# Linear-attention stage: moving the decayed-query product from the Vector engine to GpSimd, with new waits before the factor buffers are rewritten

A Trainium2 kernel in raw Bass, reviewed for correctness before it was run.

## The reference

~~~python
import jax
import jax.numpy as jnp
from jax import lax
import numpy as np
D_MODEL = 1024
BATCH = 1
SEQ = 128
DEPTH = 1
DEC_BATCH = 1
DEC_SEQ = 1024
PAST_LEN = 128
GRID_W = 64
MIX_W = D_MODEL
GLA_WIDTH = 512
GLA_HEADS = 4
GLA_DK = 64
GLA_DV = 128
GLA_LORA = 16
GLA_GATE_NORM = 16.0
GLA_CHUNK = 64
SWA_WIDTH = 512
SWA_HEAD_DIM = 64
SWA_HEADS = 8
SWA_KV_HEADS = 2
SWA_GROUP = 4
WINDOW = 128
ATTN_BLOCK = 128
ROPE_BASE = 10000.0
N_EXPERTS = 64
TOP_K = 8
N_EXPERT_GROUPS = 8
TOPK_GROUPS = 4
EXPERT_FF = 128
SHARED_FF = 256
ROUTED_SCALE = 2.5
EPS = 1e-6
IN_SIZES = (256, 256, 512, 512, 32, 512, 128, 128)
IN_COLS = 2336
kernel_name = "hybrid_gla_swa_moe_diffusion_step"
def rms_norm(x, g):
    xf = x.astype(jnp.float32)
    y = xf * lax.rsqrt(jnp.mean(xf * xf, axis=-1, keepdims=True) + EPS)
    return (y * g.astype(jnp.float32)).astype(x.dtype)
def adaln_params(cond, w_ada, b_ada):
    mod = jax.nn.silu(cond) @ w_ada + b_ada
    return [m[:, None, :] for m in jnp.split(mod, 6, axis=-1)]
def modulate(xn, shift, scale):
    return xn * (1 + scale) + shift
def split_cols(h):
    offs = np.cumsum(IN_SIZES)[:-1].tolist()
    return jnp.split(h, offs, axis=-1)
def axial_rope(x):
    t = x.shape[1]
    rows = t // GRID_W
    row = jnp.repeat(jnp.arange(rows), GRID_W)
    col = jnp.tile(jnp.arange(GRID_W), rows)
    half = SWA_HEAD_DIM // 2
    quarter = half // 2
    inv_freq = ROPE_BASE ** (-jnp.arange(quarter, dtype=jnp.float32) / quarter)
    def rot(xa, pos):
        ang = pos.astype(jnp.float32)[:, None] * inv_freq[None, :]
        cos = jnp.cos(ang)[None, :, None, :]
        sin = jnp.sin(ang)[None, :, None, :]
        x1, x2 = xa[..., :quarter], xa[..., quarter:]
        return jnp.concatenate([x1 * cos - x2 * sin, x1 * sin + x2 * cos], axis=-1)
    xf = x.astype(jnp.float32)
    out = jnp.concatenate([rot(xf[..., :half], row), rot(xf[..., half:], col)], axis=-1)
    return out.astype(x.dtype)
def sink_softmax(scores, sink, mask=None):
    if mask is not None:
        scores = jnp.where(mask, scores, -jnp.inf)
    m = jnp.maximum(jnp.max(scores, axis=-1, keepdims=True), sink)
    p = jnp.exp(scores - m)
    return p / (jnp.sum(p, axis=-1, keepdims=True) + jnp.exp(sink - m))
def gla_chunked(q, k, v, log_a, s0):
    b, t, h, dk = q.shape
    dv = v.shape[-1]
    n = t // GLA_CHUNK
    def to_chunks(z):
        return z.astype(jnp.float32).reshape(b, n, GLA_CHUNK, h, z.shape[-1]).transpose(1, 0, 3, 2, 4)
    causal = jnp.tril(jnp.ones((GLA_CHUNK, GLA_CHUNK), dtype=bool))
    def step(s, inp):
        qc, kc, vc, ac = inp
        cum = jnp.cumsum(ac, axis=2)
        o_inter = jnp.einsum('bhtk,bhkv->bhtv', qc * jnp.exp(cum), s)
        diff = cum[:, :, :, None, :] - cum[:, :, None, :, :]
        decay = jnp.exp(jnp.where(causal[None, None, :, :, None], diff, -jnp.inf))
        att = jnp.einsum('bhtk,bhsk,bhtsk->bhts', qc, kc, decay)
        o_intra = jnp.einsum('bhts,bhsv->bhtv', att, vc)
        last = cum[:, :, -1:, :]
        s_new = jnp.exp(last[:, :, 0, :, None]) * s + jnp.einsum(
            'bhsk,bhsv->bhkv', kc * jnp.exp(last - cum), vc)
        return s_new, o_inter + o_intra
    s_fin, o = lax.scan(step, s0.astype(jnp.float32),
                        (to_chunks(q), to_chunks(k), to_chunks(v), to_chunks(log_a)))
    o = o.transpose(1, 0, 3, 2, 4).reshape(b, t, h, dv)
    return o, s_fin
def gla_branch(q, k, v, g, lora, s0_f, s0_b, wa_f, ba_f, wa_b, ba_b, norm_g):
    b, t, _ = q.shape
    q = q.reshape(b, t, GLA_HEADS, GLA_DK) * (GLA_DK ** -0.5)
    k = k.reshape(b, t, GLA_HEADS, GLA_DK)
    v = v.reshape(b, t, GLA_HEADS, GLA_DV)
    lora_f, lora_b = jnp.split(lora, 2, axis=-1)
    def log_gate(z, wa, ba):
        pre = (z @ wa + ba).astype(jnp.float32)
        return (jax.nn.log_sigmoid(pre) / GLA_GATE_NORM).reshape(b, t, GLA_HEADS, GLA_DK)
    la_f = log_gate(lora_f, wa_f, ba_f)
    la_b = log_gate(lora_b, wa_b, ba_b)
    o_f, s_f = gla_chunked(q, k, v, la_f, s0_f)
    flip = lambda z: jnp.flip(z, axis=1)
    o_b, s_b = gla_chunked(flip(q), flip(k), flip(v), flip(la_b), s0_b)
    o = rms_norm(o_f + flip(o_b), norm_g)
    gate = jax.nn.silu(g.reshape(b, t, GLA_HEADS, GLA_DV).astype(jnp.float32))
    out = (o * gate).reshape(b, t, GLA_WIDTH).astype(g.dtype)
    return out, s_f.astype(v.dtype), s_b.astype(v.dtype)
def context_attention(q, k, v, sink):
    b, t = q.shape[:2]
    nb = t // ATTN_BLOCK
    qb = q.reshape(b, nb, ATTN_BLOCK, SWA_KV_HEADS, SWA_GROUP, SWA_HEAD_DIM).transpose(1, 0, 2, 3, 4, 5)
    sink_b = sink.astype(jnp.float32).reshape(SWA_KV_HEADS, SWA_GROUP)[None, :, :, None, None]
    scale = SWA_HEAD_DIM ** -0.5
    def one_block(qi):
        s = jnp.einsum('bqkgd,bskd->bkgqs', qi, k, preferred_element_type=jnp.float32) * scale
        p = sink_softmax(s, sink_b)
        return jnp.einsum('bkgqs,bskd->bqkgd', p.astype(v.dtype), v)
    o = lax.map(one_block, qb)
    return o.transpose(1, 0, 2, 3, 4, 5).reshape(b, t, SWA_WIDTH)
def latent_attention(q, k, v, k_ctx, v_ctx, sink):
    b, t = q.shape[:2]
    nb = t // ATTN_BLOCK
    lc = k_ctx.shape[1]
    qb = q.reshape(b, nb, ATTN_BLOCK, SWA_KV_HEADS, SWA_GROUP, SWA_HEAD_DIM)
    pad = ((0, 0), (ATTN_BLOCK, ATTN_BLOCK), (0, 0), (0, 0))
    kb = jnp.pad(k, pad).reshape(b, nb + 2, ATTN_BLOCK, SWA_KV_HEADS, SWA_HEAD_DIM)
    vb = jnp.pad(v, pad).reshape(b, nb + 2, ATTN_BLOCK, SWA_KV_HEADS, SWA_HEAD_DIM)
    kwin = jnp.concatenate([kb[:, :-2], kb[:, 1:-1], kb[:, 2:]], axis=2)
    vwin = jnp.concatenate([vb[:, :-2], vb[:, 1:-1], vb[:, 2:]], axis=2)
    blk = jnp.arange(nb)
    t_abs = blk[:, None] * ATTN_BLOCK + jnp.arange(ATTN_BLOCK)[None, :]
    s_abs = blk[:, None] * ATTN_BLOCK - ATTN_BLOCK + jnp.arange(3 * ATTN_BLOCK)[None, :]
    band = ((jnp.abs(t_abs[:, :, None] - s_abs[:, None, :]) <= WINDOW)
            & (s_abs[:, None, :] >= 0) & (s_abs[:, None, :] < t))
    mask = jnp.concatenate([jnp.ones((nb, ATTN_BLOCK, lc), dtype=bool), band], axis=-1)
    mask = mask[None, :, None, None, :, :]
    scale = SWA_HEAD_DIM ** -0.5
    s_ctx = jnp.einsum('bnqkgd,bskd->bnkgqs', qb, k_ctx, preferred_element_type=jnp.float32)
    s_band = jnp.einsum('bnqkgd,bnskd->bnkgqs', qb, kwin, preferred_element_type=jnp.float32)
    scores = jnp.concatenate([s_ctx, s_band], axis=-1) * scale
    sink_b = sink.astype(jnp.float32).reshape(SWA_KV_HEADS, SWA_GROUP)[None, None, :, :, None, None]
    p = sink_softmax(scores, sink_b, mask).astype(v.dtype)
    o = (jnp.einsum('bnkgqs,bskd->bnqkgd', p[..., :lc], v_ctx)
         + jnp.einsum('bnkgqs,bnskd->bnqkgd', p[..., lc:], vwin))
    return o.reshape(b, t, SWA_WIDTH)
def moe(x, router_w, router_bias, wg, wu, wd, swg, swu, swd):
    b, t, d = x.shape
    xt = x.reshape(b * t, d)
    scores = jax.nn.sigmoid((xt @ router_w).astype(jnp.float32))
    sel = scores + router_bias.astype(jnp.float32)
    grouped = sel.reshape(b * t, N_EXPERT_GROUPS, N_EXPERTS // N_EXPERT_GROUPS)
    group_score = jnp.sum(lax.top_k(grouped, 2)[0], axis=-1)
    _, top_groups = lax.top_k(group_score, TOPK_GROUPS)
    gmask = jnp.any(top_groups[..., None] == jnp.arange(N_EXPERT_GROUPS), axis=-2)
    emask = jnp.repeat(gmask, N_EXPERTS // N_EXPERT_GROUPS, axis=-1)
    _, idx = lax.top_k(jnp.where(emask, sel, -jnp.inf), TOP_K)
    w = jnp.take_along_axis(scores, idx, axis=-1)
    w = w / jnp.sum(w, axis=-1, keepdims=True) * ROUTED_SCALE
    gates = jnp.sum((idx[..., None] == jnp.arange(N_EXPERTS)).astype(jnp.float32) * w[..., None], axis=-2)
    h = jax.nn.silu(jnp.einsum('td,edf->tef', xt, wg)) * jnp.einsum('td,edf->tef', xt, wu)
    routed = jnp.einsum('tef,efd->td', h * gates[..., None].astype(h.dtype), wd)
    shared = (jax.nn.silu(xt @ swg) * (xt @ swu)) @ swd
    return (routed + shared).reshape(b, t, d)
def setup_inputs(seed: int = 0) -> dict:
    key = jax.random.key(seed)
    ks = jax.random.split(key, 32)
    L, D = DEPTH, D_MODEL
    def nrm(k, shape, scale):
        return jax.random.normal(k, shape, jnp.float32) * scale
    return {
        "x_prompt": nrm(ks[0], (BATCH, SEQ, D), 1.0),
        "x_sample": nrm(ks[1], (DEC_BATCH, DEC_SEQ, D), 1.0),
        "c": nrm(ks[2], (DEC_BATCH, D), 1.0),
        "cache_swa_k": nrm(ks[3], (DEC_BATCH, L, PAST_LEN, SWA_KV_HEADS, SWA_HEAD_DIM), 1.0),
        "cache_swa_v": nrm(ks[4], (DEC_BATCH, L, PAST_LEN, SWA_KV_HEADS, SWA_HEAD_DIM), 1.0),
        "state_gla_fwd": nrm(ks[5], (DEC_BATCH, L, GLA_HEADS, GLA_DK, GLA_DV), 0.5),
        "state_gla_bwd": nrm(ks[6], (DEC_BATCH, L, GLA_HEADS, GLA_DK, GLA_DV), 0.5),
        "c_ctx": nrm(ks[7], (D,), 1.0),
        "w_ada": nrm(ks[8], (L, D, 6 * D), 0.5 * D ** -0.5),
        "b_ada": nrm(ks[9], (L, 6 * D), 0.02),
        "norm_attn_g": 1.0 + nrm(ks[10], (L, D), 0.05),
        "norm_ffn_g": 1.0 + nrm(ks[11], (L, D), 0.05),
        "w_in": nrm(ks[12], (L, D, IN_COLS), D ** -0.5),
        "gla_wa_f": nrm(ks[13], (L, GLA_LORA, GLA_HEADS * GLA_DK), GLA_LORA ** -0.5),
        "gla_ba_f": nrm(ks[14], (L, GLA_HEADS * GLA_DK), 0.1),
        "gla_wa_b": nrm(ks[15], (L, GLA_LORA, GLA_HEADS * GLA_DK), GLA_LORA ** -0.5),
        "gla_ba_b": nrm(ks[16], (L, GLA_HEADS * GLA_DK), 0.1),
        "gla_norm_g": 1.0 + nrm(ks[17], (L, GLA_DV), 0.05),
        "swa_sink": nrm(ks[18], (L, SWA_HEADS), 0.5),
        "w_out": nrm(ks[19], (L, MIX_W, D), MIX_W ** -0.5),
        "router_w": nrm(ks[20], (L, D, N_EXPERTS), D ** -0.5),
        "router_bias": nrm(ks[21], (L, N_EXPERTS), 0.01),
        "exp_w_gate": nrm(ks[22], (L, N_EXPERTS, D, EXPERT_FF), D ** -0.5),
        "exp_w_up": nrm(ks[23], (L, N_EXPERTS, D, EXPERT_FF), D ** -0.5),
        "exp_w_down": nrm(ks[24], (L, N_EXPERTS, EXPERT_FF, D), EXPERT_FF ** -0.5),
        "sh_w_gate": nrm(ks[25], (L, D, SHARED_FF), D ** -0.5),
        "sh_w_up": nrm(ks[26], (L, D, SHARED_FF), D ** -0.5),
        "sh_w_down": nrm(ks[27], (L, SHARED_FF, D), SHARED_FF ** -0.5),
        "final_norm_g": 1.0 + nrm(ks[28], (D,), 0.05),
    }
def reference(x_prompt, x_sample, c, cache_swa_k, cache_swa_v, state_gla_fwd, state_gla_bwd,
              c_ctx, w_ada, b_ada, norm_attn_g, norm_ffn_g, w_in, gla_wa_f, gla_ba_f,
              gla_wa_b, gla_ba_b, gla_norm_g, swa_sink, w_out, router_w, router_bias,
              exp_w_gate, exp_w_up, exp_w_down, sh_w_gate, sh_w_up, sh_w_down, final_norm_g):
    xc = x_prompt
    xl = x_sample
    new_k, new_v, new_sf, new_sb = [], [], [], []
    for l in range(DEPTH):
        gla_p = (gla_wa_f[l], gla_ba_f[l], gla_wa_b[l], gla_ba_b[l], gla_norm_g[l])
        moe_p = (router_w[l], router_bias[l], exp_w_gate[l], exp_w_up[l], exp_w_down[l],
                 sh_w_gate[l], sh_w_up[l], sh_w_down[l])
        b, t, _ = xc.shape
        sh1, sc1, g1, sh2, sc2, g2 = adaln_params(c_ctx[None, :], w_ada[l], b_ada[l])
        h = modulate(rms_norm(xc, norm_attn_g[l]), sh1, sc1)
        q_g, k_g, v_g, g_g, lora, q_s, k_s, v_s = split_cols(h @ w_in[l])
        s_zero = jnp.zeros((b, GLA_HEADS, GLA_DK, GLA_DV), jnp.float32)
        gla_out, s_f, s_b = gla_branch(q_g, k_g, v_g, g_g, lora, s_zero, s_zero, *gla_p)
        kc = k_s.reshape(b, t, SWA_KV_HEADS, SWA_HEAD_DIM)
        vc = v_s.reshape(b, t, SWA_KV_HEADS, SWA_HEAD_DIM)
        attn_out = context_attention(q_s.reshape(b, t, SWA_HEADS, SWA_HEAD_DIM), kc, vc, swa_sink[l])
        xc = xc + g1 * (jnp.concatenate([gla_out, attn_out], axis=-1) @ w_out[l])
        xc = xc + g2 * moe(modulate(rms_norm(xc, norm_ffn_g[l]), sh2, sc2), *moe_p)
        new_k.append(kc)
        new_v.append(vc)
        new_sf.append(s_f)
        new_sb.append(s_b)
        b, t, _ = xl.shape
        sh1, sc1, g1, sh2, sc2, g2 = adaln_params(c, w_ada[l], b_ada[l])
        h = modulate(rms_norm(xl, norm_attn_g[l]), sh1, sc1)
        q_g, k_g, v_g, g_g, lora, q_s, k_s, v_s = split_cols(h @ w_in[l])
        gla_out, _, _ = gla_branch(q_g, k_g, v_g, g_g, lora,
                                   state_gla_fwd[:, l], state_gla_bwd[:, l], *gla_p)
        ql = axial_rope(q_s.reshape(b, t, SWA_HEADS, SWA_HEAD_DIM))
        kl = axial_rope(k_s.reshape(b, t, SWA_KV_HEADS, SWA_HEAD_DIM))
        vl = v_s.reshape(b, t, SWA_KV_HEADS, SWA_HEAD_DIM)
        attn_out = latent_attention(ql, kl, vl, cache_swa_k[:, l], cache_swa_v[:, l], swa_sink[l])
        xl = xl + g1 * (jnp.concatenate([gla_out, attn_out], axis=-1) @ w_out[l])
        xl = xl + g2 * moe(modulate(rms_norm(xl, norm_ffn_g[l]), sh2, sc2), *moe_p)
    y_prompt = rms_norm(xc, final_norm_g)
    y_sample = rms_norm(xl, final_norm_g)
    new_cache_swa_k = jnp.stack(new_k, axis=1)
    new_cache_swa_v = jnp.stack(new_v, axis=1)
    new_state_gla_fwd = jnp.stack(new_sf, axis=1)
    new_state_gla_bwd = jnp.stack(new_sb, axis=1)
    return (y_prompt, y_sample, new_cache_swa_k, new_cache_swa_v, new_state_gla_fwd, new_state_gla_bwd)
_drawn_inputs = setup_inputs
def setup_inputs(seed=0):
    import zlib
    import numpy as np
    out = dict(_drawn_inputs(seed))
    spreads = {}
    factors = {'state_gla_fwd': 8.0, 'state_gla_bwd': 8.0, 'gla_norm_g': 2.678, 'swa_sink': 8.0}
    for name, (base, spread) in spreads.items():
        noise = np.random.default_rng([zlib.crc32(name.encode()), seed]).standard_normal(out[name].shape)
        drawn = base * np.exp(spread * noise) if base else spread * noise
        out[name] = jnp.asarray(drawn.astype(out[name].dtype))
    for name, factor in factors.items():
        out[name] = (out[name] * factor).astype(out[name].dtype)
    return out
~~~

## The kernel before

This version passed the check below.

Parts that the change does not touch are left out, as marked.

~~~python
from contextlib import ExitStack
import concourse.bass as bass
from concourse import mybir
F32 = mybir.dt.float32
BF16 = mybir.dt.bfloat16
I32 = mybir.dt.int32
ALU = mybir.AluOpType
ACT = mybir.ActivationFunctionType
AX = mybir.AxisListType
P = 128
D = 1024
KD = D // P
NT = 9
T = NT * P
EPS = 1e-6
HEADS = 4
DK, DV = 64, 128
FF = 128
FS = 256
NE = 64
TOPK = 8
C_QK, C_VG, C_GG, C_LORA, C_QS, C_KV = (0, 512), (512, 512), (1024, 512), (1536, 32), (1568, 512), (2080, 256)
V_CTX, V_C, V_NA, V_NF, V_BADA, V_BAF, V_BAB, V_ROWS = 0, 8, 16, 24, 32, 80, 82, 84
def cond_of(t):
    return 0 if t == 0 else 1
def project(nc, dram, keep):
    with ExitStack() as ctx:
        def sb(name, shape, dt=F32):
            return ctx.enter_context(nc.sbuf_tensor(name, shape, dt))
        def sem(name):
            return nc.alloc_semaphore(name)
        RING = 3
# ... lines 33 to 37 left out
        NX = 3
# ... lines 39 to 45 left out
        psA = ctx.enter_context(nc.psum_tensor("psA", [P, 512], F32))
        psT = ctx.enter_context(nc.psum_tensor("psT", [P, 2, D], F32))
        NB = 3
        psP = ctx.enter_context(nc.psum_tensor("psP", [P, NB, 512], F32))
# ... lines 50 to 81 left out
        def dest(kind, m, t):
            if kind == "qk":
                return keep["qkT"][:, m, t * 384:(t + 1) * 384]
            if kind == "lora":
                return keep["loraT"][:, t * 384:(t + 1) * 384]
# ... lines 87 to 124 left out
        def _(pe):
# ... lines 126 to 152 left out
            TURNED_BEFORE = {0: range(5), 1: (5, 6), 2: (7, 8)}
# ... lines 154 to 279 left out
def linear_attention(nc, dram, keep):
    with ExitStack() as ctx:
        def sb(name, shape, dt=F32):
            return ctx.enter_context(nc.sbuf_tensor(name, shape, dt))
        def ps(name, shape):
            return ctx.enter_context(nc.psum_tensor(name, shape, F32))
        def sem(name):
            return nc.alloc_semaphore(name)
        G = 3
        W = G * P
        NG = NT // G
        UNITS = [(g, m) for g in range(NG) for m in range(4)]
        NU = len(UNITS)
        CAP = 80.0 * 16.0
# ... lines 294 to 303 left out
        cum = sb("cum", [P, 2, W])
        fac = [sb(f"fac{i}", [P, 7, W]) for i in range(2)]
        (F64, F32L, F16, FQD, FKD, FQI, FKS) = range(7)
        pr = [sb(f"pr{i}", [P, 4, W]) for i in range(2)]
        kz = [sb(f"kz{i}", [P, 3, W]) for i in range(4)]
        ksT = [sb(f"ksT{i}", [P, W]) for i in range(2)]
        ks = [sb(f"ks{i}", [P, G, P]) for i in range(2)]
        qi12 = sb("qi", [P, 2, T])
        qi = [qi12[:, 0, :], qi12[:, 1, :], keep["qkT"][:, 0, :], keep["qkT"][:, 1, :]]
        elast = sb("elast", [P, 4, NT])
        AT = [sb(f"AT{m}", [P, G, 2, P]) for m in range(4)]
        S = sb("S", [P, 4, NT, P])
# ... lines 316 to 328 left out
        pre_done, pre_read, soft_done, la_done, cum_done, dif_done = (
            sem("pre_done"), sem("pre_read"), sem("soft_done"), sem("la_done"), sem("cum_done"), sem("dif_done"))
        nba_done, key_done, qi_done = sem("nba_done"), sem("key_done"), sem("qi_done")
        act_step, dve_step = sem("gla_act_step"), sem("gla_dve_step")
        fac_done, prod_done = sem("fac_done"), sem("prod_done")
        score_done, kst_done, at_done, ks_done = sem("score_done"), sem("kst_done"), sem("at_done"), sem("ks_done")
        delta_done, s_done, pv_done, intra_done = sem("delta_done"), sem("s_done"), sem("pv_done"), sem("intra_done")
# ... lines 336 to 339 left out
            v = ap.rearrange("p (n h b) -> p n h b", h=2, b=b)
            return v[:, :, 0, :], v[:, :, 1, :]
        def sides(ap, b, m):
            lo, hi = halves(ap, b)
            return (hi, lo) if m < 2 else (lo, hi)
        block = ctx.enter_context(nc.Block())
        @block.sync
        def _(sp):
            sp.wait_ge(zeroed, 1)
            for strip in range(4):
                sp.dma_start(wab[32 * strip:32 * strip + 16, 0:256], dram["gla_wa_f"]).then_inc(const_in, 16)
                sp.dma_start(wab[32 * strip + 16:32 * strip + 32, 256:512], dram["gla_wa_b"]).then_inc(const_in, 16)
            sp.dma_start(mask[:], dram["gla_mask"]).then_inc(const_in, 16)
            sp.dma_start(normg[:], dram["gla_norm_g"].to_broadcast([P, P])).then_inc(const_in, 16)
            sp.dma_start(S0[:, 0:2, :], dram["state_f"].rearrange("(m p) v -> p m v", p=P)).then_inc(const_in, 16)
            sp.dma_start(S0[:, 2:4, :], dram["state_b"].rearrange("(m p) v -> p m v", p=P)).then_inc(const_in, 16)
            sp.wait_ge(s_done, 4)
            sp.dma_start(dram["new_f"].rearrange("(m p) v -> p m v", p=P), S[:, 0:2, 0, :]).then_inc(state_out, 16)
            sp.dma_start(dram["new_b"].rearrange("(m p) v -> p m v", p=P), S[:, 2:4, 0, :]).then_inc(state_out, 16)
            sp.wait_ge(state_out, 32)
        @block.tensor
        def _(pe):
            def pre(u):
                g, m = UNITS[u]
                if u >= 1:
                    pe.wait_ge(pre_read, u)
                else:
                    pe.wait_ge(const_in, 192)
                pe.matmul(ps_pre[:, 0:W], wab[:, m * P:(m + 1) * P], keep["loraT"][:, g * W:(g + 1) * W],
                          start=True, stop=True).then_inc(pre_done, 1)
            def scores(u):
                g, m = UNITS[u]
                b = u % 2
                pe.wait_ge(prod_done, u + 1)
                if u >= 2:
                    pe.wait_ge(at_done, u - 1)
                z = kz[m]
                heads = (slice(0, DK), slice(DK, 2 * DK))
                for i in range(G):
                    tile = slice(i * P, (i + 1) * P)
                    outs = [sides(ps_a[b][:, h, tile], 16, m) for h in range(2)]
                    for h, rows in enumerate(heads):
                        pe.matmul(outs[h][1], z[rows, 0, tile], sides(pr[b][rows, 3, tile], 16, m)[1], start=True, stop=True)
                    for h, rows in enumerate(heads):
                        pe.matmul(outs[h][0], z[rows, 1, tile], sides(pr[b][rows, 3, tile], 16, m)[0], start=True, stop=False)
                    for h, rows in enumerate(heads):
                        pe.matmul(outs[h][0], z[rows, 2, tile], sides(pr[b][rows, 2, tile], 16, m)[0], start=False, stop=True)
                for lv, size in ((1, 32), (0, 64)):
                    for i in range(G):
                        tile = slice(i * P, (i + 1) * P)
                        for n in range(P // (2 * size)):
                            lo = slice(2 * size * n, 2 * size * n + size)
                            hi = slice(2 * size * n + size, 2 * size * (n + 1))
                            q, k = (hi, lo) if m < 2 else (lo, hi)
                            for h, rows in enumerate(heads):
                                w = pr[b][rows, lv, tile]
                                last = pe.matmul(ps_a[b][:, h, tile][k, q], w[:, k], w[:, q], start=True, stop=True)
                last.then_inc(score_done, 1)
            def turn_keys(u):
                b = u % 2
                pe.wait_ge(key_done, u + 1)
                if u >= 1:
                    pe.wait_ge(ks_done, u)
                for i in range(G):
                    last = pe.transpose(ps_t[:, i * P:(i + 1) * P], ksT[b][:, i * P:(i + 1) * P], keep["ident"][:])
                last.then_inc(kst_done, 1)
            def delta(u):
                g, m = UNITS[u]
                pe.wait_ge(ks_done, u + 1)
                if u >= 1:
                    pe.wait_ge(s_done, u)
                for i in range(G):
                    for h in range(2):
                        head = 2 * (m % 2) + h
                        last = pe.matmul(ps_d[DK * h:DK * h + DK, i * P:(i + 1) * P], ks[u % 2][:, i, DK * h:DK * h + DK],
                                         keep["vg"][:, g * G + i, head * DV:(head + 1) * DV], start=True, stop=True)
                last.then_inc(delta_done, 1)
            def intra(g):
                pe.wait_ge(at_done, 4 * g + 4)
                for i in range(G):
                    t = g * G + i
                    if t >= 1:
                        pe.wait_ge(intra_done, t)
                    for head in range(HEADS):
                        for d in range(2):
                            last = pe.matmul(ps_o[:, head * DV:(head + 1) * DV], AT[2 * d + head // 2][:, i, head % 2, :],
                                             keep["vg"][:, t, head * DV:(head + 1) * DV], start=(d == 0), stop=(d == 1))
                    last.then_inc(pv_done, 1)
            pre(0)
            pre(1)
            pre(2)
            for u in range(NU + 1):
                if u < NU:
                    scores(u)
                    turn_keys(u)
                if u + 3 < NU:
                    pre(u + 3)
                if u >= 1:
                    delta(u - 1)
                    if UNITS[u - 1][1] == 3:
                        intra(UNITS[u - 1][0])
            for n, t in enumerate(range(1, NT)):
                pe.wait_ge(rec_done, 29)
                pe.wait_ge(qi_done, NU)
                if n >= 2:
                    pe.wait_ge(osum_done, n - 1)
                for half in range(2):
                    for d in range(2):
                        m = 2 * d + half
                        edge = t == (1, NT - 1)[d]
                        for h in range(2):
                            rows = slice(DK * h, DK * h + DK)
                            st = S0[rows, m, :] if edge else S[rows, m, t + (-1, 1)[d], :]
                            last = pe.matmul(ps_i[n % 2][:, h, half, :], qi[m][rows, t * P:(t + 1) * P], st,
                                             start=(d == 0), stop=(d == 1))
                last.then_inc(inter_done, 1)
        @block.scalar
        def _(act):
            nc.scalar.preload_act_table_set("natural_log_exp_and_others")
            steps = [0]
            def step(ins):
                steps[0] += 1
                ins.then_inc(act_step, 1)
                act.wait_ge(act_step, steps[0])
            def soft(u):
                g, m = UNITS[u]
                b = u % 2
                act.wait_ge(pre_done, u + 1)
                if u >= 2:
                    act.wait_ge(la_done, u - 1)
                if u == 0:
                    act.wait_ge(nba_done, 1)
                step(act.activation(lg[b][:], ps_pre[:, 0:W], ACT.Abs, bias=keep["vcol"][:, V_BAF + m:V_BAF + m + 1]))
                act.activation(ng[b][:], ps_pre[:, 0:W], ACT.Relu, scale=-1.0, bias=nba[:, m:m + 1]).then_inc(pre_read, 1)
                step(act.activation(lg[b][:], lg[b][:], ACT.Exp, scale=-1.0))
                act.activation(lg[b][:], lg[b][:], ACT.Ln, bias=1.0).then_inc(soft_done, 1)
            def factors(u):
                g, m = UNITS[u]
                b = u % 2
                act.wait_ge(dif_done, u + 1)
                c = 1.0 / 16.0
                step(act.activation(fac[b][:, FQD, :], fac[b][:, FKD, :], ACT.Exp, scale=c))
                act.activation(fac[b][:, FKD, :], fac[b][:, FKD, :], ACT.Exp, scale=-c)
                for f, size in ((F32L, 32), (F16, 16)):
                    fq, fk = sides(fac[b][:, f, :], size, m)
                    act.activation(fq, fq, ACT.Exp, scale=c)
                    act.activation(fk, fk, ACT.Exp, scale=-c)
                cq, ck = sides(cum[:, b, :], 64, m)
                fq, fk = sides(fac[b][:, F64, :], 64, m)
                for i in range(G):
                    act.activation(fq[:, i, :], cq[:, i, :], ACT.Exp, scale=c, bias=off[:, b, 0, i:i + 1])
                    act.activation(fk[:, i, :], ck[:, i, :], ACT.Exp, scale=-c, bias=off[:, b, 1, i:i + 1])
                whole, part, sign = (FQI, FKS, -c) if m < 2 else (FKS, FQI, c)
                act.activation(fac[b][:, whole, :], cum[:, b, :], ACT.Exp, scale=-sign)
                for i in range(G):
                    tile = slice(i * P, (i + 1) * P)
                    act.activation(fac[b][:, part, tile], cum[:, b, tile], ACT.Exp, scale=sign, bias=off[:, b, 2, i:i + 1])
                act.activation(elast[:, m, g * G:(g + 1) * G], off[:, b, 2, :], ACT.Exp).then_inc(fac_done, 1)
            def move_keys(u):
                act.wait_ge(kst_done, u + 1)
                if u >= 2:
                    act.wait_ge(delta_done, u - 1)
                act.activation(ks[u % 2][:].rearrange("p i k -> p (i k)"), ps_t[:, 0:W], ACT.Copy).then_inc(ks_done, 1)
            soft(0)
            soft(1)
            factors(0)
            soft(2)
            factors(1)
            for u in range(NU + 1):
                if u >= 1:
                    move_keys(u - 1)
                    if u + 2 < NU:
                        soft(u + 2)
                if u + 2 < NU:
                    factors(u + 2)
            act.wait_ge(pv_done, NT)
            for t in range(NT):
                src = keep["vg"][:, t, :] if t == 0 else osum[t % 2]
                act.wait_ge(intra_done if t == 0 else osum_done, 1 if t == 0 else t)
                for head in range(HEADS):
                    step(act.activation(sq[:, head * DV:(head + 1) * DV], src[:, head * DV:(head + 1) * DV], ACT.Square,
                                        accum_out=ms[:, t, head:head + 1]))
                step(act.activation(lnm[:, t, :], ms[:, t, :], ACT.Ln, scale=1.0 / DV, bias=keep["eps"][:]))
                act.activation(rs[:, t, :], lnm[:, t, :], ACT.Exp, scale=-0.5).then_inc(rs_done, 1)
        @block.gpsimd
        def _(pool):
            pool.memset(wab[:], 0.0).then_inc(zeroed, 1)
            for i in range(4):
                pool.memset(kz[i][:], 0.0).then_inc(zeroed, 1)
            pool.wait_ge(zeroed, 5)
            for u, (g, m) in enumerate(UNITS):
                b = u % 2
                q = keep["qkT"][:, m % 2, g * W:(g + 1) * W]
                k = keep["qkT"][:, 2 + m % 2, g * W:(g + 1) * W]
                z = kz[m]
                pool.wait_ge(fac_done, u + 1)
                if u >= 2:
                    pool.wait_ge(score_done, u - 1)
                for lv, f, size in ((0, F64, 64), (1, F32L, 32)):
                    for src, wq in ((q, 0), (k, 1)):
                        pool.tensor_tensor(sides(pr[b][:, lv, :], size, m)[wq], sides(src, size, m)[wq],
                                           sides(fac[b][:, f, :], size, m)[wq], ALU.mult)
                pool.tensor_tensor(sides(pr[b][:, 2, :], 16, m)[0], sides(q, 16, m)[0], sides(fac[b][:, F16, :], 16, m)[0], ALU.mult)
                pool.tensor_tensor(pr[b][:, 3, :], q, fac[b][:, FQD, :], ALU.mult)
                pool.tensor_tensor(sides(z[:, 0, :], 16, m)[1], sides(k, 16, m)[1], sides(fac[b][:, FKD, :], 16, m)[1], ALU.mult)
                pool.tensor_tensor(sides(z[:, 1, :], 16, m)[0], sides(k, 16, m)[0], sides(fac[b][:, FKD, :], 16, m)[0], ALU.mult)
                pool.tensor_tensor(sides(z[:, 2, :], 16, m)[1], sides(k, 16, m)[1], sides(fac[b][:, F16, :], 16, m)[1], ALU.mult).then_inc(prod_done, 1)
            for t in range(NT):
                g3 = keep["gg"][:, t, :].rearrange("p (h v) -> p h v", h=HEADS)
                pool.tensor_tensor(g3, g3, normg[:].unsqueeze(1).to_broadcast([P, HEADS, DV]), ALU.mult).then_inc(gate_done, 1)
        @block.vector
        def _(dve):
            steps = [0]
            def step(ins):
                steps[0] += 1
                ins.then_inc(dve_step, 1)
                dve.wait_ge(dve_step, steps[0])
            dve.memset(restart[:], 1.0).then_inc(dve_step, 1)
            steps[0] = 1
            dve.wait_ge(dve_step, 1)
            step(dve.memset(restart[:].rearrange("p (n b) -> p n b", b=P)[:, :, 0:1], 0.0))
            for m in range(3):
                dve.memset(AT[m][:], 0.0)
            step(dve.memset(AT[3][:], 0.0))
            def cumulate(u):
                g, m = UNITS[u]
                b = u % 2
                dve.wait_ge(soft_done, u + 1)
                dve.scalar_tensor_tensor(out=la[:], in0=ng[b][:], scalar=-1.0, in1=lg[b][:],
                                         op0=ALU.mult, op1=ALU.subtract).then_inc(la_done, 1)
                dve.wait_ge(la_done, u + 1)
                if u >= 2:
                    dve.wait_ge(prod_done, u - 1)
                c = cum[:, b, :]
                c3 = c.rearrange("p (n b) -> p n b", b=P)
                if m < 2:
                    dve.tensor_tensor_scan(c, restart[:], la[:], 0.0, ALU.mult, ALU.add).then_inc(cum_done, 1)
                    end = c3[:, :, P - 1]
                else:
                    step(dve.tensor_tensor_scan(tmp[:], restart[:], la[:], 0.0, ALU.mult, ALU.add))
                    dve.tensor_tensor(c, la[:], tmp[:], ALU.subtract).then_inc(cum_done, 1)
                    end = tmp[:].rearrange("p (n b) -> p n b", b=P)[:, :, P - 1]
                dve.wait_ge(cum_done, u + 1)
                for f, size in ((FKD, 8), (F32L, 32), (F16, 16)):
                    n = 2 * size
                    cv = c.rearrange("p (n b) -> p n b", b=n)
                    at = size - 1 if m < 2 else size
                    last = dve.tensor_tensor(fac[b][:, f, :].rearrange("p (n b) -> p n b", b=n), cv,
                                             cv[:, :, at:at + 1].to_broadcast([P, W // n, n]), ALU.subtract)
                middle = c3[:, :, 63 if m < 2 else 64]
                dve.tensor_scalar(off[:, b, 0, :], middle, -1.0 / 16.0, None, ALU.mult)
                dve.tensor_scalar(off[:, b, 1, :], middle, 1.0 / 16.0, None, ALU.mult)
                step(dve.tensor_scalar(off[:, b, 2, :], end, 1.0 / 16.0, None, ALU.mult))
                dve.tensor_scalar(fac[b][:, FKD, :], fac[b][:, FKD, :], CAP, -CAP, ALU.min, ALU.max).then_inc(dif_done, 1)
            def decayed_keys(u):
                g, m = UNITS[u]
                b = u % 2
                dve.wait_ge(fac_done, u + 1)
                if u >= 2:
                    dve.wait_ge(kst_done, u - 1)
                dve.tensor_tensor(ksT[b][:], keep["qkT"][:, 2 + m % 2, g * W:(g + 1) * W], fac[b][:, FKS, :],
                                  ALU.mult).then_inc(key_done, 1)
            def decayed_queries(u):
                g, m = UNITS[u]
                dve.wait_ge(prod_done, u + 1)
                q = keep["qkT"][:, m % 2, g * W:(g + 1) * W]
                dve.tensor_tensor(qi[m][:, g * W:(g + 1) * W], q, fac[u % 2][:, FQI, :], ALU.mult).then_inc(qi_done, 1)
            def keep_scores(u):
                g, m = UNITS[u]
                dve.wait_ge(score_done, u + 1)
                if u >= 4:
                    dve.wait_ge(pv_done, G * g)
                sel = mask[:, m // 2, :].unsqueeze(1).to_broadcast([P, 2, P])
                for i in range(G):
                    last = dve.copy_predicated(AT[m][:, i, :, :], sel, ps_a[u % 2][:, :, i * P:(i + 1) * P])
                last.then_inc(at_done, 1)
            def keep_delta(u):
                g, m = UNITS[u]
                dve.wait_ge(delta_done, u + 1)
                dve.tensor_copy(S[:, m, g * G:(g + 1) * G, :],
                                ps_d[:, 0:W].rearrange("p (i v) -> p i v", i=G)).then_inc(s_done, 1)
            def keep_intra(g):
                for i in range(G):
                    t = g * G + i
                    dve.wait_ge(pv_done, t + 1)
                    dve.tensor_copy(keep["vg"][:, t, :], ps_o[:]).then_inc(intra_done, 1)
            dve.tensor_scalar(nba[:], keep["vcol"][:, V_BAF:V_BAF + 4], -1.0, None, ALU.mult).then_inc(nba_done, 1)
            dve.wait_ge(const_in, 192)
            cumulate(0)
            cumulate(1)
            decayed_keys(0)
            for u in range(NU + 1):
                if u < NU:
                    decayed_queries(u)
                if u + 2 < NU:
                    cumulate(u + 2)
                if u + 1 < NU:
                    decayed_keys(u + 1)
                if u >= 1:
                    keep_delta(u - 1)
                    if UNITS[u - 1][1] == 3:
                        keep_intra(UNITS[u - 1][0])
                if u < NU:
                    keep_scores(u)
            dve.wait_ge(s_done, NU)
            done = 0
            for n in range(7):
                for m in range(4):
                    t = 1 + n if m < 2 else NT - 1 - n
                    before = S0[:, m, :] if n == 0 else S[:, m, t + (-1 if m < 2 else 1), :]
                    if n:
                        dve.wait_ge(rec_done, done - 3)
                    dve.scalar_tensor_tensor(out=S[:, m, t, :], in0=before, scalar=elast[:, m, t:t + 1], in1=S[:, m, t, :],
                                             op0=ALU.mult, op1=ALU.add).then_inc(rec_done, 1)
                    done += 1
            dve.wait_ge(rec_done, done)
            dve.memset(tmp[:, 0:1], 0.0).then_inc(rec_done, 1)
            def finish(t):
                src = keep["vg"][:, t, :] if t == 0 else osum[t % 2]
                s3 = src.rearrange("p (h v) -> p h v", h=HEADS)
                dve.wait_ge(rs_done, t + 1)
                step(dve.tensor_tensor(s3, s3, rs[:, t, :].unsqueeze(2).to_broadcast([P, HEADS, DV]), ALU.mult))
                dve.wait_ge(gate_done, t + 1)
                dve.tensor_tensor(keep["gg"][:, t, :], src, keep["gg"][:, t, :], ALU.mult).then_inc(gla_done, 1)
            for t in range(1, NT + 1):
                if t < NT:
                    dve.wait_ge(inter_done, t)
                    if t >= 3:
                        dve.wait_ge(gla_done, t - 1)
                    for h in range(2):
                        def mine(ap):
                            return ap.rearrange("p (m h v) -> p h m v", h=2, v=DV)[:, h, :, :]
                        last = dve.tensor_tensor(mine(osum[t % 2]), ps_i[(t - 1) % 2][:, h, :, :],
                                                 mine(keep["vg"][:, t, :]), ALU.add)
                    last.then_inc(osum_done, 1)
                finish(t - 1)
def window_attention(nc, dram, keep):
    with ExitStack() as ctx:
        def sb(name, shape, dt=F32):
            return ctx.enter_context(nc.sbuf_tensor(name, shape, dt))
        def ps(name, shape):
            return ctx.enter_context(nc.psum_tensor(name, shape, F32))
        def sem(name):
            return nc.alloc_semaphore(name)
        NH, HD = 8, 64
        ITEMS, RING, FIRST = 8, 3, 16
        SLOTS = 10
        SCALE = HD ** -0.5
        ck = sb("cache_k", [P, P])
        cv = sb("cache_v", [P, P])
        rope = sb("rope", [P, 8, 2, HD])
        bias = sb("band", [P, 896])
        sink = sb("sink", [P, NH])
        rq = [sb(f"rq{i}", [P, 640]) for i in range(2)]
        rt = sb("rt", [P, 640])
        kT = sb("kT", [P, SLOTS * P])
        NQ = 2
        qT = [sb(f"qT{i}", [P, 4, P]) for i in range(NQ)]
        NP_ = 4
        sc = [sb(f"sc{i}", [P, 512]) for i in range(NP_)]
        prT = [sb(f"prT{i}", [P, 512]) for i in range(4)]
        mx = sb("att_mx", [P, NT, NH])
        nmx = sb("att_nmx", [P, NT, NH])
        sm = sb("att_sm", [P, NT, NH])
        es = sb("att_es", [P, NT, NH])
        rden = sb("att_rden", [P, NT, NH])
        ring = [sb(f"ada_ring{i}", [P, KD, 512]) for i in range(RING)]
        row = sb("ada_row", [P, 512])
        zero = sb("zero_row", [P, D])
        zeroed, sums_zero = sem("zero_made"), sem("sums_zero")
        ps_q = ps("ps_q", [P, 512])
        ps_k = ps("ps_k", [P, 512])
        ps_s = [ps(f"ps_s{i}", [P, 512]) for i in range(2)]
        ps_p = [ps(f"ps_p{i}", [P, 512]) for i in range(2)]
        ps_o = [ps(f"ps_ao{i}", [P, 512]) for i in range(2)]
        condZ = sb("condZ2", [P, KD, 32])
        const_in, cond_zero, cond_kept = sem("att_const_in"), sem("cond2_zeroed"), sem("cond2_kept")
        ring_in = [sem(f"ada_ring_in{i}") for i in range(RING)]
        ada_done, row_kept, row_turned, mod_kept = sem("ada2_done"), sem("ada2_row_kept"), sem("ada2_row_turned"), sem("mod_kept")
        rope_step, rope_done = sem("rope_step"), sem("rope_done")
        kT_done, kT_kept, qT_done, qT_kept = sem("kT_done"), sem("kT_kept"), sem("qT_done"), sem("qT_kept")
        s_done, m_done, p_done, pT_done, pT_act, pT_dve = sem("qk_done"), sem("max_done"), sem("p_done"), sem("pT_done"), sem("pT_act"), sem("pT_dve")
        o_done, es_in, es_done, den_done, att_done, step_done = (sem("o_done"), sem("es_in"), sem("es_done"),
                                                                 sem("den_done"), sem("att_done"), sem("att_step"))
        STEPS = [(t, g * 4 + r) for t in range(NT) for r in range(4) for g in range(2)]
        def windows(t):
            if t == 0:
                return [(0, 9, 1)]
            lo, hi = max(1, t - 1), min(8, t + 1)
            return [(0, 0, 1), (P, lo, hi - lo + 1)]
        def width(t):
            return P * sum(n for _, _, n in windows(t))
        def values(slot, g):
            cols = slice(P + g * HD, P + g * HD + HD)
            if slot == 0:
                return cv[:, g * HD:(g + 1) * HD]
            return keep["kv"][:, slot % 9, cols]
        block = ctx.enter_context(nc.Block())
        @block.sync
        def _(sp):
            sp.dma_start(ck[:], dram["cache_k"]).then_inc(const_in, 16)
            sp.dma_start(cv[:], dram["cache_v"]).then_inc(const_in, 16)
            sp.dma_start(rope[:], dram["rope"]).then_inc(const_in, 16)
            sp.dma_start(bias[:], dram["band"]).then_inc(const_in, 16)
            sp.dma_start(sink[:], dram["sink"].to_broadcast([P, NH])).then_inc(const_in, 16)
            for i in range(ITEMS):
                if i >= RING:
                    sp.wait_ge(ada_done, i - RING + 1)
                c0 = FIRST * P + i * 512
                sp.dma_start(ring[i % RING][:], dram["w_ada"].rearrange("(j p) n -> p j n", p=P)[:, :, c0:c0 + 512]).then_inc(ring_in[i % RING], 16)
                if i == 0:
                    sp.wait_ge(zeroed, 1)
                for k in range(*((2 * i, 2 * i + 2) if i < 2 else (i + 2, i + 3))):
                    rows = dram["y"][k % 2].rearrange("(p t) n -> p t n", p=P)[:, 4 * (k // 2):4 * (k // 2) + 4, :]
                    sp.dma_start(rows, zero[:].unsqueeze(1).to_broadcast([P, 4, D])).then_inc(sums_zero, 16)
            sp.wait_ge(sums_zero, 160)
        @block.gpsimd
        def _(pool):
            pool.memset(zero[:], 0.0).then_inc(zeroed, 1)
            pool.wait_ge(const_in, 80)
            for n, t in enumerate(range(1, NT)):
                if n >= 2:
                    pool.wait_ge(qT_done, n)
                    pool.wait_ge(kT_done, n + 1)
                r = rq[n % 2]
                for src, dst, heads in ((keep["qs"][:, t, :], slice(0, 512), 8), (keep["kv"][:, t, 0:128], slice(512, 640), 2)):
                    cos = rope[:, t - 1, 0, :].unsqueeze(1).to_broadcast([P, heads, HD])
                    o3 = r[:, dst].rearrange("p (h d) -> p h d", d=HD)
                    pool.tensor_tensor(o3, src.rearrange("p (h d) -> p h d", d=HD), cos, ALU.mult)
                    x4 = src.rearrange("p (h a b d) -> p h a b d", a=2, b=2, d=16)
                    t4 = rt[:, dst].rearrange("p (h a b d) -> p h a b d", a=2, b=2, d=16)
                    s4 = rope[:, t - 1, 1, :].rearrange("p (a b d) -> p a b d", a=2, b=2)
                    for b in range(2):
                        last = pool.tensor_tensor(t4[:, :, :, b, :], x4[:, :, :, 1 - b, :],
# ... lines 774 to 779 left out
        def _(pe):
# ... lines 781 to 852 left out
            N = len(STEPS) // 2
# ... lines 854 to 876 left out
        def _(act):
# ... lines 878 to 899 left out
            N = len(STEPS) // 2
# ... lines 901 to 922 left out
        def _(dve):
# ... lines 924 to 959 left out
            N = len(STEPS) // 2
# ... lines 961 to 978 left out
HALF = P // 2
NBMAX = 104
TAB = NBMAX + 4
SUM_ROWS = T + P
NOWHERE = 1 << 20
def out_and_route(nc, dram, keep):
    with ExitStack() as ctx:
        def sb(name, shape, dt=F32):
            return ctx.enter_context(nc.sbuf_tensor(name, shape, dt))
        def ps(name, shape):
            return ctx.enter_context(nc.psum_tensor(name, shape, F32))
        def sem(name):
            return nc.alloc_semaphore(name)
        GE = 8
# ... lines 993 to 1022 left out
        M = sb("r_M", [P, NT, NE])
# ... lines 1024 to 1071 left out
        QUARTERS = [(w, c, q) for w in range(4) for c in range(2) for q in range(2)]
# ... lines 1073 to 1494 left out
def experts(nc, dram, keep):
    with ExitStack() as ctx:
        def sb(name, shape, dt=F32):
            return ctx.enter_context(nc.sbuf_tensor(name, shape, dt))
        def ps(name, shape):
            return ctx.enter_context(nc.psum_tensor(name, shape, F32))
        def sem(name):
            return nc.alloc_semaphore(name)
        NW = 8
        AHEAD = 4
        FOURS = NBMAX // 4
# ... lines 1506 to 1740 left out
def combine(nc, dram, keep):
    with ExitStack() as ctx:
        def sb(name, shape, dt=F32):
            return ctx.enter_context(nc.sbuf_tensor(name, shape, dt))
        def sem(name):
            return nc.alloc_semaphore(name)
        H = D // 2
        NS = 4
        NB = 6
# ... lines 1750 to 1757 left out
        ps_r = [ctx.enter_context(nc.psum_tensor(f"ps_r7_{i}", [P, 512], F32)) for i in range(2)]
# ... lines 1759 to 1833 left out
def program(nc, dram):
    with ExitStack() as ctx:
        def sb(name, shape, dt=F32):
            return ctx.enter_context(nc.sbuf_tensor(name, shape, dt))
# ... lines 1838 to 1845 left out
        dram["h2"] = nc.dram_tensor("h2_rows", (T, D), F32, kind="Internal").ap()
        dram["y"] = [nc.dram_tensor(f"sum_rows{i}", (2 * SUM_ROWS, D), F32, kind="Internal").ap() for i in range(2)]
# ... lines 1848 to 1850 left out
        with ExitStack() as mixer:
            def sb(name, shape, dt=F32):
                return mixer.enter_context(nc.sbuf_tensor(name, shape, dt))
# ... lines 1854 to 1856 left out
            with ExitStack() as inner:
                def sb(name, shape, dt=F32):
                    return inner.enter_context(nc.sbuf_tensor(name, shape, dt))
                keep["vg"] = sb("vg", [P, NT, 512])
                keep["kv"] = sb("kv", [P, NT, 256])
                keep["qkT"] = sb("qkT", [P, 4, T])
                keep["loraT"] = sb("loraT", [P, T])
                stage(project)
                stage(linear_attention)
                stage(window_attention)
            with ExitStack() as late:
                def sb(name, shape, dt=F32):
                    return late.enter_context(nc.sbuf_tensor(name, shape, dt))
# ... lines 1870 to 1874 left out
                with nc.sbuf_tensor("h2T", [P, KD, T], F32) as h2T:
# ... lines 1876 to 1904 left out
def kernel(**inputs):
# ... lines 1906 to 1932 left out
    dram = {n: nc.dram_tensor("in_" + n, x.shape, mybir.dt.from_np(x.dtype), kind="ExternalInput").ap() for n, x in host.items()}
    dram["x"] = lambda t: dram["xp"] if t == 0 else dram["xs"][(t - 1) * P:t * P, :]
    for n, s in outs:
        dram[n] = nc.dram_tensor("out_" + n, s, F32, kind="ExternalOutput").ap()
# ... lines 1937 to 1942 left out
~~~

## The change

The change takes one elementwise product per unit, query times `FQI` factor, off the busy Vector queue. It places that product at the end of the GpSimd unit loop, where the same query slice has just been used. `qi_done` is now raised by GpSimd. The Scalar engine waits explicitly on `qi_done` and `key_done` before it refills a factor buffer, because the old ordering through Vector program order no longer covers the moved reader.

~~~diff
--- before.py
+++ after.py
@@ -476,8 +476,11 @@
             def factors(u):
                 g, m = UNITS[u]
                 b = u % 2
                 act.wait_ge(dif_done, u + 1)
+                if u >= 2:
+                    act.wait_ge(qi_done, u - 1)
+                    act.wait_ge(key_done, u - 1)
                 c = 1.0 / 16.0
                 step(act.activation(fac[b][:, FQD, :], fac[b][:, FKD, :], ACT.Exp, scale=c))
                 act.activation(fac[b][:, FKD, :], fac[b][:, FKD, :], ACT.Exp, scale=-c)
                 for f, size in ((F32L, 32), (F16, 16)):
@@ -543,8 +546,11 @@
                 pool.tensor_tensor(pr[b][:, 3, :], q, fac[b][:, FQD, :], ALU.mult)
                 pool.tensor_tensor(sides(z[:, 0, :], 16, m)[1], sides(k, 16, m)[1], sides(fac[b][:, FKD, :], 16, m)[1], ALU.mult)
                 pool.tensor_tensor(sides(z[:, 1, :], 16, m)[0], sides(k, 16, m)[0], sides(fac[b][:, FKD, :], 16, m)[0], ALU.mult)
                 pool.tensor_tensor(sides(z[:, 2, :], 16, m)[1], sides(k, 16, m)[1], sides(fac[b][:, F16, :], 16, m)[1], ALU.mult).then_inc(prod_done, 1)
+                if m >= 2:
+                    pool.wait_ge(prod_done, u + 1)
+                pool.tensor_tensor(qi[m][:, g * W:(g + 1) * W], q, fac[b][:, FQI, :], ALU.mult).then_inc(qi_done, 1)
             for t in range(NT):
                 g3 = keep["gg"][:, t, :].rearrange("p (h v) -> p h v", h=HEADS)
                 pool.tensor_tensor(g3, g3, normg[:].unsqueeze(1).to_broadcast([P, HEADS, DV]), ALU.mult).then_inc(gate_done, 1)
         @block.vector
@@ -598,13 +604,8 @@
                 if u >= 2:
                     dve.wait_ge(kst_done, u - 1)
                 dve.tensor_tensor(ksT[b][:], keep["qkT"][:, 2 + m % 2, g * W:(g + 1) * W], fac[b][:, FKS, :],
                                   ALU.mult).then_inc(key_done, 1)
-            def decayed_queries(u):
-                g, m = UNITS[u]
-                dve.wait_ge(prod_done, u + 1)
-                q = keep["qkT"][:, m % 2, g * W:(g + 1) * W]
-                dve.tensor_tensor(qi[m][:, g * W:(g + 1) * W], q, fac[u % 2][:, FQI, :], ALU.mult).then_inc(qi_done, 1)
             def keep_scores(u):
                 g, m = UNITS[u]
                 dve.wait_ge(score_done, u + 1)
                 if u >= 4:
@@ -628,10 +629,8 @@
             cumulate(0)
             cumulate(1)
             decayed_keys(0)
             for u in range(NU + 1):
-                if u < NU:
-                    decayed_queries(u)
                 if u + 2 < NU:
                     cumulate(u + 2)
                 if u + 1 < NU:
                     decayed_keys(u + 1)
~~~

## The check

The check is the build for the chip, then a run in the instruction-level simulator with its race detector on. The run must end, and the outputs must be finite and agree with the reference within bounds. The ways it can end:

A. it passes
B. a data race: two accesses to the same memory (SBUF, PSUM or DRAM) that nothing orders, a PSUM bank conflict among them
C. a semaphore race: a wait that different increments can meet, or an increment or clear that is not ordered with a wait and can change what the wait sees
D. deadlock or hang: instructions wait on each other for ever, whether the build finds the cycle, the simulator stops, or the run times out
E. NaN or inf turns up in an output or on the way
F. wrong values: finite, but they differ from the reference by more than the check allows
G. a read of memory that was never written or still holds another tile's data, or an access out of bounds
H. the build refuses the kernel: no space, an operand or instruction that the hardware rules do not allow, or a check of the builder such as low-precision accumulation
I. the chip stops the program with an error

## The review, before the run

Setting: NT = 9 and G = 3, so NG = 3 and NU = 12. The buffers `fac`, `pr` and `cum` alternate on `u % 2`.

**`fac[b][:, FQI, :]`, reuse after two units (highest risk).**
- Scalar writes it in `factors(u)`. GpSimd now reads it after the `prod_done` increment, so `prod_done` no longer covers this read.
- The old chain (Vector reads, then `cumulate(u+2)`, then `dif_done`) is gone for this reader.
- The replacement is `act.wait_ge(qi_done, u - 1)` for `u >= 2`. For `factors(2)` it needs 1, which is unit 0 finished. For `factors(11)` it needs 10, which is units 0 to 9 finished. The previous user of the buffer is always unit u-2, so the count is exact.
- The wait precedes every write in `factors`.

**`FKS`.** Vector reads it in `decayed_keys(u-2)`. `key_done >= u-1` covers that read. `dif_done` still implies it through Vector order as well.

**The other factor slices.** `cumulate(u)` still has `dve.wait_ge(prod_done, u - 1)` before it rewrites `cum`, `FKD`, `F32L`, `F16` and `off`. `FQD` and `F64` are rewritten by Scalar after `dif_done`, which follows that same wait. The late GpSimd read touches only the `FQI` row, which `cumulate` never writes.

**In-place queries, m = 2 and 3.**
- `qi[2]` and `qi[3]` are `keep["qkT"]` rows 0 and 1, so the product overwrites its own source.
- The other readers of that slice are the products of this unit and those of unit u-2 (m-2, same g), including that unit's `qi` product.
- All are earlier GpSimd instructions, and `pool.wait_ge(prod_done, u + 1)` waits for the last product of this unit. The old kernel relied on the same inference, that one increment on the last product covers the earlier ones.
- Vector reads only rows 2 and 3, through `2 + m % 2`. Later groups use another column slice.

**m = 0 and 1.** The output is a fresh slice of `qi12`, written once, and the input is only read. No wait is needed.

**GpSimd cores.** The Trainium skill, "GPSIMD Engine Reference", warns that consecutive instructions are not a barrier between cores when partitions cross. Here the operands share partitions elementwise, so each core keeps to its own data.

**PE reader.** `pe.wait_ge(qi_done, NU)` asks for 12. GpSimd raises it once per unit, 12 times, and no other engine raises it now. All `qi` writes are therefore ordered before the inter-chunk matmuls.

**Vector waits that disappeared.** `decayed_queries` waited on `prod_done >= u+1`.
- For u up to 9, `cumulate(u+2)` makes the same wait.
- For u = 10 and 11, what remains is ordered by its own semaphores: `decayed_keys(11)` by `fac_done` and `kst_done`, `keep_delta` by `delta_done`, `keep_scores` by `score_done`.

**Deadlock.**
- `factors(v)` already needs `dif_done >= v+1`, so `cumulate(v)` has seen `prod_done >= v-1`.
- Unit v-2 on GpSimd then has only its `qi` product left, whose one wait is on its own, already issued, last product.
- `decayed_keys(v-2)` precedes `cumulate(v)` in Vector order. At the start, `decayed_keys(0)` needs only `fac_done >= 1`.
- The new waits close no cycle.

**Semaphores.** Each has one incrementing engine, only grows, and is waited on with `>=`. `key_done` gains a second waiter, which is harmless.

**Build and numerics.** All operands are fp32 in SBUF, as in the neighbouring GpSimd products, here with shape [128, 384]. The arithmetic is the same single multiply.

**Least trust.** The declarations of `sq` and `osum` are not shown, and `osum` may be a view of an older buffer. Writes to `osum` follow `inter_done`, which follows `qi_done >= 12`, so they are safe even over `fac`. Writes to `sq` follow `pv_done >= 9`, which implies the last products but not the last `qi` product. An alias of `sq` onto `fac[1]`'s `FQI` row or onto the last `qi` slice would race.

Chances: A 93%, B 3%, C 0.5%, D 1%, E 0.5%, F 1%, G 0.5%, H 0.4%, I 0.1%.

Forecast: A

## The result

The version passed the check. It also gave the right result on a Trainium2 chip.

## An earlier try

An earlier version of this change failed with a data race:

~~~text
RaceCondition: Single-core race (core 0)
WRITE(qkT) without proper synchronization with prior op READ(qkT) which is Pool instruction #31, but this WRITE is only synchronized with Pool instructions through #20.
Prior Instruction I-2419 :  PL TensorTensor wait:S[score_done]>=1 out=[dt.float32@pr0_set:[[1536, 128], [128, 3], [1, 64]]] in=[dt.float32@qkT_set:[[4608, 128], [128, 3], [1, 64]], dt.float32@fac0_set:[[2688, 128], [128, 3], [1, 64]]] op=AluOpType.mult 
Current Instruction I-2428 :  PL TensorTensor out=[dt.float32@qkT_set:[[4608, 128], [1, 384]]] in=[dt.float32@qkT_set:[[4608, 128], [1, 384]], dt.float32@fac0_set+1920:[[2688, 128], [1, 384]]] op=AluOpType.mult  update:S[qi_done]++1
~~~

From that version to this one:

~~~diff
--- before.py
+++ after.py
@@ -541,18 +541,20 @@
                 for lv, f, size in ((0, F64, 64), (1, F32L, 32)):
                     for src, wq in ((q, 0), (k, 1)):
                         pool.tensor_tensor(sides(pr[b][:, lv, :], size, m)[wq], sides(src, size, m)[wq],
                                            sides(fac[b][:, f, :], size, m)[wq], ALU.mult)
                 pool.tensor_tensor(sides(pr[b][:, 2, :], 16, m)[0], sides(q, 16, m)[0], sides(fac[b][:, F16, :], 16, m)[0], ALU.mult)
                 pool.tensor_tensor(pr[b][:, 3, :], q, fac[b][:, FQD, :], ALU.mult)
                 pool.tensor_tensor(sides(z[:, 0, :], 16, m)[1], sides(k, 16, m)[1], sides(fac[b][:, FKD, :], 16, m)[1], ALU.mult)
                 pool.tensor_tensor(sides(z[:, 1, :], 16, m)[0], sides(k, 16, m)[0], sides(fac[b][:, FKD, :], 16, m)[0], ALU.mult)
                 pool.tensor_tensor(sides(z[:, 2, :], 16, m)[1], sides(k, 16, m)[1], sides(fac[b][:, F16, :], 16, m)[1], ALU.mult).then_inc(prod_done, 1)
+                if m >= 2:
+                    pool.wait_ge(prod_done, u + 1)
                 pool.tensor_tensor(qi[m][:, g * W:(g + 1) * W], q, fac[b][:, FQI, :], ALU.mult).then_inc(qi_done, 1)
             for t in range(NT):
                 g3 = keep["gg"][:, t, :].rearrange("p (h v) -> p h v", h=HEADS)
                 pool.tensor_tensor(g3, g3, normg[:].unsqueeze(1).to_broadcast([P, HEADS, DV]), ALU.mult).then_inc(gate_done, 1)
         @block.vector
         def _(dve):
             steps = [0]
             def step(ins):
                 steps[0] += 1
~~~

## Which parts matter

Each of these was run through the same check:

- the change without its part at lines 480 to 480 (from `c = 1.0 / 16.0`) of the kernel before: failed with a data race ("RaceCondition: Single-core race (core 0) / WRITE(fac0) without proper synchronization with prior op READ(fac0) which is Pool instruction #20, but this WRITE is only synchronized with Pool instructions through #19. / Prior Instruction I-2385 :  PL TensorTensor out=[dt.float32@qi_set:[[2304, 128], [1, 384]]] in=[dt.float32@qkT_set:[[4608, 128], [1, 384]], dt.float32@fac0_set+1920:[[2688, 128], [1, 384]]] op=AluOpType.mult  update:S[qi_done]++1")
- the change without its part at lines 547 to 547 (from `for t in range(NT):`) of the kernel before: deadlocked ("DeadlockException: Deadlock detected! / simulate(): machine quiescent with 40 timeline(s) still parked — deadlock: /   core 0 I-1092: parked on SemWait { wait: SyncWait { sync_type: semaphore, id: 120, ant_name: Some("s_done"), wait_mode: sem_ge_imm, wait_value: Some(4), wait_reg: None }, receive_overhead_ns: 0 }")
- the change without its part at lines 602 to 606 (from `def decayed_queries(u):`) of the kernel before: passed the check

## Why

The move puts a reader and an in-place writer on another queue. It loses two orderings that came with `decayed_queries`: the read of `FQI` before Vector's `cumulate(u+2)`, and the wait `dve.wait_ge(prod_done, u + 1)` before the overwrite. The change has a line for each. A run left out the second line alone; the first was left out only together with the `key_done` wait.

**The in-place write.** For m of 2 and 3, `qi[m]` is a row of `keep["qkT"]`, so the moved product writes over the query slice that earlier GpSimd products read. It stands later in the same queue, but the check does not count that as order.

The earlier try lacked `if m >= 2:` / `pool.wait_ge(prod_done, u + 1)` and failed with "WRITE(qkT) without proper synchronization with prior op READ(qkT) which is Pool instruction #31". The prior instruction carries `wait:S[score_done]>=1`. With `pool.wait_ge(score_done, u - 1)` that is u = 2, first product.

The numbers fit. The run without the Scalar waits shows Pool #20 writing `qi_set` at offset 0, which is unit 0's query product. Each unit has ten GpSimd products, so #30 ends unit 1 and #31 starts unit 2. Being synchronized only through #20 matches what Scalar's `qi_done` wait passes on to unit 2 through `fac_done`. The added wait covers every product of the unit up to the one that raises `prod_done`.

For m of 0 and 1 the output is `qi12`, written once per slice. No earlier access needs ordering, and the passing version has no wait there.

**Reuse of the `FQI` row.** Scalar refills `fac[u % 2]` every second unit. GpSimd's read now follows the `prod_done` increment, so Vector's wait on `prod_done` cannot cover it. `act.wait_ge(qi_done, u - 1)` asks for 1 at u = 2, which is unit 0 finished.

Without the two Scalar waits the run reports a WRITE(fac0) racing with Pool #20, synchronized only "through #19". #19 is the product that raises `prod_done`, one instruction short. By the code, a count of `u - 2` would leave the same gap (not run).

**The count for the matmuls.** PE waits `pe.wait_ge(qi_done, NU)`, that is 12, and GpSimd raises it once in each of 12 units.

The run without the moved product deadlocked. In code order, Scalar reaches `factors(2)` in its loop at u = 0, ahead of `move_keys(0)` at u = 1. The only remaining increments of `qi_done` would have stood at the end of GpSimd's units, and this run left them out. So Scalar waits for a count that nothing raises. `move_keys(0)` never runs and `ks_done` stays 0. PE parks in `turn_keys(1)`, before `delta(0)`, so `s_done` never rises. The printed wait on `s_done` 4 is the end of that chain.

**What is not settled.**
- The two Scalar waits were removed together. `key_done` alone was not run. The version before passed without it, and Vector still issues `decayed_keys(u)` before `cumulate(u+2)`, so it looks redundant.
- Putting back the body of `decayed_queries` passed, but its call stays removed, so that run only adds unused code.
- The race message for `fac0` does not print the writing instruction. In the printed code only Scalar writes the `FQI` row under that name; the declaration of `osum`, which Vector writes later, is not shown.

## On a chip

The version also gave the right result on a Trainium2 chip. Whether the move saves time stays open; nothing is shown for it. The Trainium skill, "SBUF — State Buffer", says a Vector instruction with two SBUF inputs contends with a GpSimd instruction that reads SBUF, so the moved product may still hold Vector up.

## The review in hindsight

The forecast of a pass was right, and two steps decided it. The first is "The replacement is `act.wait_ge(qi_done, u - 1)` for `u >= 2`", with the remark that `prod_done` no longer covers the moved read. The run without those waits failed exactly there, one Pool instruction short. The second is that for m of 2 and 3 "the product overwrites its own source" and that the `prod_done` wait covers the unit's last product. The earlier try failed without that wait.

The paragraph on GpSimd cores argues that "each core keeps to its own data". That is right about accesses between cores, but it does not stand in for the `prod_done` wait: the earlier try shows that the check refuses the in-place write without it.

## What to carry to other kernels

When an operation moves to another engine, list the orderings it had by its place in the old queue and by its own waits, and find a semaphore line for each one. A read placed after the increment that used to announce the buffer free is no longer covered by that increment: one instruction was enough for a race here. In this check the in-place write needed a wait on earlier reads although they sat in the same GpSimd queue. If the moved instruction raises a semaphore, recount the increments behind every wait on it: a wait for more than ever come stops the waiting engine, and the message may name a wait far away, while a wait for too few lets the engine go early.
